# A change to a kernel

A Trainium2 kernel in raw Bass. Each change is traced through the code before it is run; then its result is given, and at the end why.

## The inputs

From the reference program:

~~~python
D_MODEL = 1024
BATCH = 1
SEQ = 256
DEPTH = 2
DEC_BATCH = 8
DEC_SEQ = 1
PAST_LEN = 2048
PAGE_SIZE = 128
N_MIXERS = 2
N_A_LAYERS = (DEPTH + 1) // 2
N_B_LAYERS = DEPTH // 2
CHUNK = 128
GMLP_WIDTH = D_MODEL
GMLP_GROUPS = 8
GMLP_GROUP_DIM = GMLP_WIDTH // GMLP_GROUPS
CONV_WIDTH = 31
CONV_STATE = CONV_WIDTH - 1
N_MEM = 256
XATTN_HEADS = 4
XATTN_HEAD_DIM = D_MODEL // XATTN_HEADS
FFN_DIM = 2816
N_EXPERTS = 8
TOP_K = 2
EXPERT_DIM = 3584
RMS_EPS = 1e-6
LN_EPS = 1e-5
kernel_name = "hybrid_gmlp_conformer_xattn_moe_step"
_drawn_inputs = setup_inputs
def setup_inputs(seed: int = 0) -> dict:
    key = jax.random.key(seed)
    ks = iter(jax.random.split(key, 40))
    def nrm(shape, scale):
        return jax.random.normal(next(ks), shape, jnp.float32) * scale
    def gain(shape):
        return 1.0 + nrm(shape, 0.05)
    d = D_MODEL
    return {
        "x_prompt": nrm((BATCH, SEQ, d), 1.0),
        "x_sample": nrm((DEC_BATCH, DEC_SEQ, d), 1.0),
        "mem_prompt": nrm((BATCH, N_MEM, d), 1.0),
        "cache_mem_k": nrm((DEPTH, DEC_BATCH, N_MEM, XATTN_HEADS, XATTN_HEAD_DIM), 1.0),
        "cache_mem_v": nrm((DEPTH, DEC_BATCH, N_MEM, XATTN_HEADS, XATTN_HEAD_DIM), 1.0),
        "state_conv": nrm((N_B_LAYERS, DEC_BATCH, CONV_STATE, d), 0.5),
        "norm_mix": gain((DEPTH, d)),
        "norm_xattn": gain((DEPTH, d)),
        "norm_ffn": gain((DEPTH, d)),
        "norm_mem": gain((DEPTH, d)),
        "norm_final": gain((d,)),
        "w_xq": nrm((DEPTH, d, d), d ** -0.5),
        "w_xk": nrm((DEPTH, d, d), d ** -0.5),
        "w_xv": nrm((DEPTH, d, d), d ** -0.5),
        "w_xo": nrm((DEPTH, d, d), d ** -0.5),
        "a_w_in": nrm((N_A_LAYERS, d, 2 * GMLP_WIDTH), d ** -0.5),
        "a_ln_g": gain((N_A_LAYERS, GMLP_WIDTH)),
        "a_ln_b": nrm((N_A_LAYERS, GMLP_WIDTH), 0.02),
        "a_w_s": nrm((N_A_LAYERS, GMLP_GROUPS, CHUNK, CHUNK), CHUNK ** -0.5),
        "a_b_s": 1.0 + nrm((N_A_LAYERS, GMLP_GROUPS, CHUNK), 0.1),
        "a_w_out": nrm((N_A_LAYERS, GMLP_WIDTH, d), GMLP_WIDTH ** -0.5),
        "b_w_pw1": nrm((N_B_LAYERS, d, 2 * d), d ** -0.5),
        "b_w_dw": nrm((N_B_LAYERS, CONV_WIDTH, d), CONV_WIDTH ** -0.5),
        "b_b_dw": nrm((N_B_LAYERS, d), 0.02),
        "b_ln_g": gain((N_B_LAYERS, d)),
        "b_ln_b": nrm((N_B_LAYERS, d), 0.02),
        "b_w_pw2": nrm((N_B_LAYERS, d, d), d ** -0.5),
        "ffn_w_gate": nrm((N_A_LAYERS, d, FFN_DIM), d ** -0.5),
        "ffn_w_up": nrm((N_A_LAYERS, d, FFN_DIM), d ** -0.5),
        "ffn_w_down": nrm((N_A_LAYERS, FFN_DIM, d), FFN_DIM ** -0.5),
        "moe_w_router": nrm((N_B_LAYERS, d, N_EXPERTS), d ** -0.5),
        "moe_w_gate": nrm((N_B_LAYERS, N_EXPERTS, d, EXPERT_DIM), d ** -0.5),
        "moe_w_up": nrm((N_B_LAYERS, N_EXPERTS, d, EXPERT_DIM), d ** -0.5),
        "moe_w_down": nrm((N_B_LAYERS, N_EXPERTS, EXPERT_DIM, d), EXPERT_DIM ** -0.5),
    }
def setup_inputs(seed=0):
    import zlib
    import numpy as np
    out = dict(_drawn_inputs(seed))
    spreads = {}
    factors = {'norm_xattn': 2.901, 'a_ln_b': 2.883}
    for name, (base, spread) in spreads.items():
        noise = np.random.default_rng([zlib.crc32(name.encode()), seed]).standard_normal(out[name].shape)
        drawn = base * np.exp(spread * noise) if base else spread * noise
        out[name] = __import__('jax').numpy.asarray(drawn.astype(out[name].dtype))
    for name, factor in factors.items():
        out[name] = (out[name] * factor).astype(out[name].dtype)
    return out
~~~

## The kernel

This version passes the check below. Parts that the changes do not touch are left out, as marked.

~~~python
from contextlib import ExitStack
import concourse.bass as bass
from concourse import mybir
F32 = mybir.dt.float32
F32R = mybir.dt.float32r
I32 = mybir.dt.int32
ALU = mybir.AluOpType
ACT = mybir.ActivationFunctionType
AX = mybir.AxisListType
P = 128
D = 1024
KT = D // P
TP = 256
TS = 8
T = TP + TS
MEM = 256
HEADS = 4
HD = D // HEADS
CHUNK = 128
TAPS = 31
STATE = TAPS - 1
FFN = 2816
FT = FFN // P
EXPERTS = 8
EDIM = 3584
RMS_EPS = 1e-6
LN_EPS = 1e-5
SCALE = float(HD) ** -0.5
RAW = 6
SPLIT = 3
PIECE = 2048
PC = 256
(V_MEM, V_MIX, V_XATT, V_FFN, V_ALNG, V_ALNB, V_BDW, V_BLNG, V_BLNB, V_DW) = (0, 2, 4, 6, 8, 9, 10, 11, 12, 13)
NV = V_DW + TAPS
PE_CONV = (5, 6, 7)
# ... lines 36 to 42 stand in the diff
        for k in range(4):
            out.append((k, j))
        if j >= 3:
            out.append((4, j - 3))
        if j >= SHARED + 5:
            out.append((5, j - 5))
    for j in range(TAPS - 5, TAPS):
        if j >= TAPS - 3:
            out.append((4, j))
        out.append((5, j))
    return out
CONV = conv_units()
EARLY = 4
PE_UNITS = [(k, j) for k in PE_CONV for j in range(PE_TAPS[k])]
def pe_share(o):
    return PE_UNITS[len(PE_UNITS) * o // 8:len(PE_UNITS) * (o + 1) // 8]
EC = 512
CH = EDIM // EC
CAP = 128
# ... lines 62 to 93 left out
        groups.append(g)
    return out, groups, first
PIECES, GROUP, FIRST = dense_pieces()
ND = len(PIECES)
assert ND % RAW == 0 and ND % SPLIT == 0
EP = []
for _c in range(CH):
    EP += [("g", _c, 0), ("g", _c, 1), ("u", _c, 0), ("u", _c, 1)]
    if _c:
        EP += [("d", _c - 1, 0), ("d", _c - 1, 1)]
EP += [("d", CH - 1, 0), ("d", CH - 1, 1)]
NE = len(EP)
assert NE % RAW == 0 and NE % SPLIT == 0
OPEN = 4
TURN = [(0, p) for p in range(OPEN, NE - 2)] + [(1, p) for p in range(OPEN)] + [(0, NE - 2), (0, NE - 1)]
LAST_TURN = [(0, p) for p in range(OPEN, NE)]
PAIRS = 2 * T
ROWS = (P, P, TS)
# ... lines 112 to 118 stand in the diff
    + [("rms_ffn0", 1), ("rms_mix1", 1), ("state_t", 4), ("pconv", len(PE_CONV)), ("ln_a1", 1), ("k_tok1", 4), ("ln_b1", 1), ("c_tok", 4)]
    + [(n + "1", c) for n, c in _ATT] + [("ya", 3), ("route", 1), ("yb", 3), ("pos", 2)]
):
    AUX[_name] = _n
    _n += _count
def job_no(name, j=0):
    kind = name[:-1]
# ... lines 126 to 132 stand in the diff
READ = {n: (KT - 1) * i for i, n in enumerate(["a_out", "o0", "pw2"])}
XN = {n: 8 * i for i, n in enumerate(["mix0", "mixed", "conv"])}
SQ = {n: i + 1 for i, n in enumerate(["mix0", "in_v", "xatt0", "ffn0", "mix1", "xatt1"])}
class Own:
    def __init__(self, eng, chain):
        self.eng, self.chain, self.count, self.waited = eng, chain, 0, 0
    def __call__(self, ins):
        self.count += 1
        return ins.then_inc(self.chain, 1)
    def settle(self, lag=0):
        self.until(self.count - lag)
    def until(self, count):
        if count > self.waited:
            self.waited = count
            self.eng.wait_ge(self.chain, count)
def build_step(nc, ctx, a, out):
    place = [-(-nc.sbuf_base // 32) * 32]
    def at(name, shape, dt, off=None):
# ... lines 151 to 153 left out
        if off is None:
            off = place[0]
            place[0] += -(-size // 32) * 32
        assert off % 32 == 0 and off + size <= nc.sbuf_usable_end, (name, off + size, nc.sbuf_usable_end)
        return nc.alloc_sbuf_tensor_at(name, shape, dt, offset=off)
    def sem(name):
        return ctx.enter_context(nc.semaphore(name))
    raw = at("raw", [P, RAW, PIECE], F32)
    whi = at("whi", [P, SPLIT, PIECE], F32R)
    wlo = at("wlo", [P, SPLIT, PIECE], F32R)
# ... lines 164 to 166 left out
    stat_off = place[0]
    stat = at("stat", [P, 3, T], F32)
    sprob = at("sprob", [P, 2, TS * HEADS], F32)
    pick = at("pick", [P, TS, TS], F32)
# ... lines 171 to 174 left out
    b_off = place[0]
# ... lines 176 to 178 left out
    sq_off = place[0]
    sq = at("sq", [P, KT, T], F32)
    c_off = place[0]
    memT = at("memT", [P, KT, MEM], F32)
    kT = at("kT", [P, KT, MEM], F32)
    vm = at("vm", [P, 2, D], F32)
    e_off = place[0]
# ... lines 186 to 200 left out
    pT = at("pT", [P, 2, HEADS, TP], F32, e_off + 8448)
    qs = at("qs", [TS, D], F32, e_off + 16640)
    kv = at("kv", [P, 3, 2, D], F32, e_off + 20736)
    va = at("va", [P, 2, D], F32, e_off)
    vb = at("vb", [P, 2, D], F32, c_off + 8192)
    vc = at("vc", [P, 2, D], F32, sq_off)
    dq = at("dq", [P, 4, 4, P], F32, e_off + 8448)
    sc = at("sc", [P, 2, TS * HEADS], F32, e_off + 45312)
    att = at("att", [P, 64], F32, e_off + 45568)
    psm = at("psm", [TS * HEADS, MEM], F32, e_off + 45824)
    pr = at("pr", [P, 2, HEADS, MEM], F32, sq_off)
# ... lines 212 to 255 left out
    landed = [sem(f"raw{i}_landed") for i in range(RAW)]
    hi_done, lo_done, piece_done, tile0_done = sem("hi_done"), sem("lo_done"), sem("piece_done"), sem("tile0_done")
    evac = [sem(f"bank{i}_evac") for i in range(4)]
    aux_ready = sem("aux_ready")
    aux_free = [sem(f"aux{i}_free") for i in range(4)]
    act_own, dve_own, pool_own = sem("act_own"), sem("dve_own"), sem("pool_own")
    x_done, xn_done, xh_done, xoh_done, osh_done, mh_done, m_done, sq_done = (
        sem(n) for n in ("x_done", "xn_done", "xh_done", "xoh_done", "osh_done", "mh_done", "m_done", "sq_done"))
    consts, ld_x, ld_rows, ld_ws, ld_misc, ld_state, ld_wr, ld_grow = (
        sem(n) for n in ("consts", "ld_x", "ld_rows", "ld_ws", "ld_misc", "ld_state", "ld_wr", "ld_grow"))
    ld_gain = sem("ld_gain")
    ld_mem = [sem(f"ld_mem{m}") for m in range(2)]
    kv_in = [sem(f"kv{i}_in") for i in range(3)]
    mem_sum, mem_root, mem_n, ws_masked, kst_out, vm_out, stored, eps_set = (
        sem(n) for n in ("mem_sum", "mem_root", "mem_n", "ws_masked", "kst_out", "vm_out", "stored", "eps_set"))
    ah_done, a_done, lnsq_done, lnv_done, conv_done, nmax_done, p_done, snmax_done, sp_done, vused, pad_done = (
        sem(n) for n in ("ah_done", "a_done", "lnsq_done", "lnv_done", "conv_done", "nmax_done", "p_done", "snmax_done",
                         "sp_done", "vused", "pad_done"))
    gate_gap, gate_exp, mask_done, flag_ready, moe_const = (
        sem(n) for n in ("gate_gap", "gate_exp", "mask_done", "flag_ready", "moe_const"))
    t_ready, xt_ready, idx_ready, sca_ready, prep_ready = (
        sem(n) for n in ("t_ready", "xt_ready", "idx_ready", "sca_ready", "prep_ready"))
    tok_stored, xn_ready, xg_in, idx_done, ot_done, scattered, ot_free, zeroed, yl_in, part_added = (
        sem(n) for n in ("tok_stored", "xn_ready", "xg_in", "idx_done", "ot_done", "scattered", "ot_free", "zeroed", "yl_in",
                         "part_added"))
    silu_done, hTh_done, xeh_done, oeh_done = (sem(n) for n in ("silu_done", "hTh_done", "xeh_done", "oeh_done"))
# ... lines 282 to 289 stand in the diff
    y_stored, taps_done = sem("y_stored"), sem("taps_done")
    x_read = sem("x_read")
    fin_start, fin_sum, fin_root, fin_done = (sem(n) for n in ("fin_start", "fin_sum", "fin_root", "fin_done"))
    def by_row_tiles(w):
        return w.rearrange("(t p) n -> p t n", p=P)
    W = {"a_in": by_row_tiles(a["a_w_in"][0]), "a_out": by_row_tiles(a["a_w_out"][0]),
         "gate": by_row_tiles(a["ffn_w_gate"][0]), "up": by_row_tiles(a["ffn_w_up"][0]),
         "down": by_row_tiles(a["ffn_w_down"][0]), "pw1": by_row_tiles(a["b_w_pw1"][0]),
         "pw2": by_row_tiles(a["b_w_pw2"][0])}
    for i in range(2):
        for n in "qkvo":
            W[f"x{n}{i}"] = by_row_tiles(a[f"w_x{n}"][i])
    moe = {"g": a["moe_w_gate"].rearrange("o e (t p) n -> p (o e t) n", p=P),
           "u": a["moe_w_up"].rearrange("o e (t p) n -> p (o e t) n", p=P),
           "d": a["moe_w_down"].rearrange("o e (t p) n -> p (o e t) n", p=P)}
    def moe_source(e, p):
        kind, c, half = EP[p]
        if kind == "d":
            return moe["d"][:, bass.ds(e * (EDIM // P) + 4 * c, 4), half * EC:(half + 1) * EC]
        return moe[kind][:, bass.ds(e * KT + 4 * half, 4), c * EC:(c + 1) * EC]
    def place_no(ps, e, i):
        return ND + ps * (EXPERTS * NE) + e * NE + OPEN + i
    def chunk(ps, e, c):
        return 2 + 7 * EXPERTS * ps + 7 * e + c
    def parts_rows(x):
        return x[0:2 * TP, :].rearrange("(t p k) d -> p t k d", p=P, k=2)
    def tile_ready(n, o):
        return (tile0_done, GROUP[n] + 1) if o == 0 else (piece_done, n + 1)
    def tile_out(n, o):
        return evac[2 * (GROUP[n] % 2) + o], GROUP[n] // 2 + 1
    def stage_out(stage, count):
        return tile_out(FIRST[stage] + count - 1, 1)
    def ring_slot(r):
        return kv[:, r % 3, :, :], (kv_in[r % 3], 16 * (r // 3 + 1))
    def key_slot(i, r):
        return ring_slot(12 * i + r)
# ... lines 326 to 333 stand in the diff
        return tile_out(FIRST[stage] + (k // 2 + 1) * (count // 4) - 1, k % 2)
    def job_out(name, j=0):
        n = job_no(name, j)
        return aux_free[n % 4], n // 4 + 1
    def job_bank(name, j=0):
        return bank[4 + job_no(name, j) % 4]
    def piece_bank(n, o):
        return bank[2 * (GROUP[n] % 2) + o]
    block = ctx.enter_context(nc.Block())
    @block.sync
    def _(sp):
        for m in range(2):
            sp.dma_start(mem_in[:, m, :], a["mem_prompt"][0, m * P:(m + 1) * P, :]).then_inc(ld_mem[m], 16)
        for n, (w, k0, nk, c0, _, _) in enumerate(PIECES):
            if n == 2:
                sp.dma_start(x_in[:, 0:2, :], a["x_prompt"][0].rearrange("(m p) d -> p m d", p=P)).then_inc(ld_x, 16)
                sp.dma_start(x_in[0:TS, 2, :], a["x_sample"].rearrange("b s d -> (b s) d")).then_inc(ld_x, 16)
                sp.dma_start(ws_in[:, :, :], a["a_w_s"][0].rearrange("g t s -> t g s")).then_inc(ld_ws, 16)
            if n >= RAW:
# ... lines 353 to 360 left out
        def run_pass(ps):
            for p in range(OPEN):
                load(ps, 0, p - OPEN, 0, p)
            if isinstance(ps, int) and ps == 0:
                for e in range(EXPERTS - 1):
                    for i, (de, p) in enumerate(TURN):
                        load(ps, e, i, de, p)
            else:
                with sp.Fori(0, EXPERTS - 1) as e:
                    for i, (de, p) in enumerate(TURN):
                        load(ps, e, i, de, p)
        def end_pass(ps):
            for i, (de, p) in enumerate(LAST_TURN):
# ... lines 374 to 393 left out
    def _(pool):
# ... lines 395 to 408 left out
        def store_memory(i, stage):
            pool.wait_ge(*stage_out(f"v{i}", 4))
            pool.dma_start(out["v"][i, 0].rearrange("(m p) h d -> p m (h d)", p=P), vm[:, :, :]).then_inc(vm_out, 16)
            pool.wait_ge(*job_out(f"k_tok{i}", 3))
            pool.dma_start(out["k"][i, 0].rearrange("(m p) h d -> p m (h d)", p=P), stage[:, :, :]).then_inc(kst_out, 16)
        def load_caches(i):
            for r in range(8):
                h, half = r // 2, r % 2
                if r >= 3:
                    pool.wait_ge(*keys_free(i, r - 3))
                dst, (loaded, _) = key_slot(i, r)
                pool.dma_start(dst.rearrange("p m d -> p (m d)").rearrange("p (s m d) -> p s m d", s=4, m=2),
                               a["cache_mem_k"][i, 4 * half:4 * half + 4, :, h, :].rearrange("s (m p) d -> p s m d", p=P))\
                    .then_inc(loaded, 16)
            for s in VALUES:
                if s < 3:
                    pool.wait_ge(*keys_free(i, s + 5))
                elif s < 5:
                    pool.wait_ge(dq_done, 16 * (i + 1))
# ... lines 428 to 438 stand in the diff
        pool.wait_ge(*job_out("v_smp", 1))
        pool.dma_start(out["chunk"].rearrange("l b s d -> (l b s) d"), vs_out[:, :]).then_inc(stored, 16)
        pool.wait_ge(kst_out, 16)
        pool.wait_ge(stored, 16)
        pool.wait_ge(x_done, XW["mixed"] + 8)
        load_caches(0)
        pool.wait_ge(x_done, XW["att0"] + 8)
        own(pool.memset(zeros[:, :, :], 0.0))
        own.settle()
        for t in range(2):
            pool.dma_start(parts_rows(parts_dram)[:, t, :, :], zeros[:, :, :]).then_inc(zeroed, 16)
        pool.dma_start(parts_dram[2 * TP:PAIRS, :].rearrange("(p k) d -> p k d", k=2), zeros[0:TS, :, :]).then_inc(zeroed, 16)
        pool.wait_ge(zeroed, 48)
        pool.wait_ge(piece_done, FIRST["pw1"])
        pool.memset(ce[:, :, 0:STATE], 0.0).then_inc(pad_done, 1)
        for half in range(2):
            src = a["state_conv"][0, 4 * half:4 * half + 4].rearrange("s j d -> (s j) d")
            pool.dma_start(st_in[:, half, :], src).then_inc(ld_state, 16)
# ... lines 457 to 468 left out
        pool.wait_ge(vm_out, 32)
# ... lines 470 to 534 left out
    def _(pe):
        def aux(name, j=0):
            n = job_no(name, j)
            if n >= 4:
                pe.wait_ge(aux_free[n % 4], n // 4)
            return bank[4 + n % 4]
        def product(stage, count, hi, lo, ready=None, tokens_stationary=False, start=0, post=None):
            last_read = FIRST[stage] + 3 if stage in READ else None
            for n in range(FIRST[stage] + start, FIRST[stage] + start + count):
                _, k0, nk, _, opens, closes = PIECES[n]
                g = GROUP[n]
                pe.wait_ge(lo_done, n + 1)
                for o in range(2):
# ... lines 548 to 550 left out
                    for k in range(nk):
                        if ready is not None and n == FIRST[stage] and o == 0:
                            pe.wait_ge(ready[0], ready[1] + k + 1)
                        w_hi = whi[:, n % SPLIT, k * PC:(k + 1) * PC]
                        w_lo = wlo[:, n % SPLIT, k * PC:(k + 1) * PC]
# ... lines 556 to 576 left out
        def channel_sum(job, src, waits, order=range(KT)):
            y = aux(job)
# ... lines 579 to 585 left out
        def turn(dst, src, rows_):
            return pe.transpose(dst, src, ident[0:rows_, 0:rows_])
        pe.wait_ge(consts, 2)
        pe.wait_ge(ld_gain, 16)
        turn(aux("gain")[:, 0:2 * KT], rows[0:2 * KT, 0, :], 2 * KT).then_inc(aux_ready, 1)
        pe.wait_ge(mem_n, 2)
        for j in range(4):
            y = aux("mem_t", j)
# ... lines 594 to 602 left out
        y = aux("vec")
        for t in range(3):
            n_rows = min(P, NV * KT - t * P)
            mm = turn(y[:, t * P:t * P + n_rows], rows[0:n_rows, t, :], n_rows)
        mm.then_inc(aux_ready, 1)
        pe.wait_ge(ld_x, 32)
        for k in range(KT):
            y = aux("x_t", k)
            for m in range(2):
                turn(y[:, m * P:(m + 1) * P], x_in[:, m, k * P:(k + 1) * P], P)
            turn(y[:, TP:T], x_in[0:TS, 2, k * P:(k + 1) * P], TS).then_inc(aux_ready, 1)
        pe.wait_ge(ld_ws, 16)
        for j in range(2):
            y = aux("ws_t", j)
            for gg in range(4):
                mm = turn(y[:, gg * P:(gg + 1) * P], ws_in[:, 4 * j + gg, :], P)
            mm.then_inc(aux_ready, 1)
        pe.matmul(aux("ws_0")[:, 0:KT], ones[0:1, :], ws_in[0:1, :, 0], start=True, stop=True).then_inc(aux_ready, 1)
        conv_bank = {}
        def conv_share(n):
            for k, j in pe_share(n - FIRST["k1"]):
                u = PE_UNITS.index((k, j))
                if j == 0:
                    pe.wait_ge(glu_done, KT)
                    conv_bank[k] = aux("pconv", PE_CONV.index(k))
# ... lines 628 to 631 left out
        def keys_turned(i):
            pe.wait_ge(*stage_out(f"k{i}", 4))
            for j in range(4):
                y = aux(f"k_tok{i}", j)
                m, half = j // 2, j % 2
                for kk in range(4):
                    mm = turn(y[:, kk * P:(kk + 1) * P], kT[:, 4 * half + kk, m * P:(m + 1) * P], P)
# ... lines 639 to 650 left out
        def samples_turned():
            for j in range(2):
                y = aux("v_smp", j)
                for kk in range(4):
                    mm = turn(y[0:TS, kk * P:(kk + 1) * P], vT[:, 4 * j + kk, TP:T], P)
                mm.then_inc(aux_ready, 1)
        for j in range(4):
            y = aux("v_tok", j)
            c, half = j % 2, j // 2
            pe.wait_ge(lnv_done, 4 * half + 4)
            for kk in range(4):
                mm = turn(y[:, kk * P:(kk + 1) * P], vT[:, 4 * half + kk, c * CHUNK:(c + 1) * CHUNK], P)
# ... lines 663 to 666 left out
        for j in range(4):
            y = aux("mixed", j)
# ... lines 669 to 681 left out
        def attention(i):
            def spread(h):
                for jj in range(4):
                    j = 4 * h + jj
                    y = aux(f"q_bc{i}", j)
                    pe.wait_ge(dq_done, 16 * i + j + 1)
                    pe.matmul(y[:, :], ones[:, :], dq[:, jj, :, :].rearrange("p b n -> p (b n)"),
                              start=True, stop=True).then_inc(aux_ready, 1)
            def scores(j):
                y = aux(f"scores{i}", j)
# ... lines 692 to 700 left out
            for h in range(HEADS - 1):
                product(f"q{i}", 1, x_hi, x_lo, start=h + 1)
                spread(h)
            pe.wait_ge(*tile_out(FIRST[f"q{i}"] + 1, 1))
            scores(0)
            scores(1)
            pe.wait_ge(*stage_out(f"q{i}", 4))
            scores(2)
            scores(3)
            spread(HEADS - 1)
            for j in range(4):
                tt, mt = j // 2, j % 2
                y = aux(f"p_t{i}", j)
                pe.wait_ge(p_done, 4 * i + tt + 3)
                for h in range(HEADS):
                    mm = turn(y[:, h * P:(h + 1) * P], pr[:, tt, h, mt * P:(mt + 1) * P], P)
                mm.then_inc(aux_ready, 1)
            pe.wait_ge(*job_out(f"q_bc{i}", 15))
            y = aux(f"s_t{i}")
            for mt in range(2):
# ... lines 721 to 727 stand in the diff
                    for mt in range(2):
# ... lines 729 to 751 stand in the diff
            for k in range(KT):
                mm = turn(y[:, k * TS:(k + 1) * TS], qs[:, k * P:(k + 1) * P], TS)
            mm.then_inc(aux_ready, 1)
            if i == 0:
                product("o0", 4, x_hi, x_lo, (x_done, XW["att0"]))
        attention(0)
        normed_product("gate_up", 22, "ffn0")
        for start in range(3):
            pe.wait_ge(a_done, min(FT, KT * (start + 1)))
            product("down", 1, ah[:, :, :], al[:, :, :], start=start)
        product("down", 9, ah[:, :, :], al[:, :, :], start=3)
        normed_product("pw1", 8, "mix1")
        pe.wait_ge(ld_state, 32)
        for j in range(4):
            y = aux("state_t", j)
            half, kq = j // 2, j % 2
            for kk in range(4):
                mm = turn(y[:, kk * 120:(kk + 1) * 120], st_in[:, half, (4 * kq + kk) * P:(4 * kq + kk + 1) * P], 4 * STATE)
# ... lines 770 to 776 left out
        for j in range(4):
            y = aux("c_tok", j)
            for kk in range(4):
                k = 4 * (j % 2) + kk
                if j < 2:
                    mm = turn(y[0:STATE, kk * P:(kk + 1) * P], ce[:, k, TP:TP + STATE], P)
                else:
                    mm = turn(y[0:TS, kk * P:(kk + 1) * P], se[:, k, :, STATE], P)
# ... lines 785 to 788 left out
        def residual_turned(name, half):
            for tt, n_rows in TT:
                y = aux(name, tt)
                for kk in range(4):
                    k = 4 * half + kk
                    pe.wait_ge(*residual_out("o1", 4, k))
                    mm = turn(y[0:n_rows, kk * P:(kk + 1) * P], hT[:, k, tt * P:tt * P + n_rows], P)
# ... lines 796 to 807 left out
        route = aux("route")
# ... lines 809 to 815 left out
        y = aux("pos", 0)
# ... lines 817 to 823 left out
        y = aux("pos", 1)
# ... lines 825 to 837 left out
        def tokens_turned(ps, e, half, dst=XB):
# ... lines 839 to 841 left out
            for k in range(4):
                mm = turn(dst[:, k * P:(k + 1) * P], xg[:, (4 * half + k) * P:(4 * half + k + 1) * P], P)
# ... lines 844 to 855 left out
        def transposes(ps, e, c, side):
            pe.wait_ge(h_done, chunk(ps, e, c) + 1)
            pe.wait_ge(hTl_done, chunk(ps, e, c))
            for k in range(4):
                mm = turn(TB[:, k * P:(k + 1) * P], hb[:, side, k * P:(k + 1) * P], P)
            mm.then_inc(t_ready, 1)
        def piece(ps, e, i, de, p, slot, last=False):
# ... lines 863 to 878 left out
            if half == 0:
# ... lines 880 to 883 left out
                elif kind == "u":
# ... lines 885 to 889 left out
            elif opens and kind == "g":
                pe.wait_ge(xel_done, 2 * (8 * ps + x) + 2)
            y = {"g": G[side], "u": U[side], "d": ACC[half]}[kind]
            n = (OPEN + i) % SPLIT
# ... lines 894 to 906 left out
        def expert(ps, e, slot):
            for i, (de, p) in enumerate(TURN):
                piece(ps, e, i, de, p, slot)
        def last_expert(ps):
            e = EXPERTS - 1
            for i, (de, p) in enumerate(LAST_TURN):
                piece(ps, e, i, de, p, e % 2, last=True)
            for j, dst in enumerate((XB, TB, ACC[0], ACC[1], G[1], U[1])):
# ... lines 915 to 950 left out
    def _(act):
# ... lines 952 to 954 left out
        def split(n):
            act.wait_ge(landed[n % RAW], 16 * (n // RAW + 1))
            if n >= SPLIT:
                act.wait_ge(piece_done, n - SPLIT + 1)
            w = width(n)
            act.activation(whi[:, n % SPLIT, 0:w], raw[:, n % RAW, 0:w], ACT.Copy).then_inc(hi_done, 1)
        def pieces(stage, count, post=None, start=0, tail=None):
            for n in range(FIRST[stage] + start, FIRST[stage] + start + count):
                if post is not None:
                    post(n)
                if tail is not None and n == FIRST[stage] + start + count - 1:
                    tail()
                split(n + SPLIT)
        def job_copy(name, j, dst, rows_=P, cols=512):
            act.wait_ge(aux_ready, job_no(name, j) + 1)
            act.activation(dst, job_bank(name, j)[0:rows_, 0:cols], ACT.Copy).then_inc(job_out(name, j)[0], 1)
        def root(job, slot, eps):
            act.wait_ge(aux_ready, AUX[job] + 1)
# ... lines 973 to 978 left out
        def residual_hi(row, before, count, after):
            for k in range(KT):
                if before in READ and k < KT - 1:
                    act.wait_ge(x_read, READ[before] + k + 1)
                elif before in READ:
                    act.wait_ge(piece_done, FIRST[after])
                act.wait_ge(*residual_out(before, count, k))
                act.activation(xh[:, k, :], hT[:, k, :], ACT.Copy, scale=vecs[:, k, row:row + 1]).then_inc(xh_done, 1)
        def normed_pieces(stage, count, tag, post=None):
            pieces(stage, 1)
            root("rms_" + tag, 0, eps_r)
            if post is not None:
                post(FIRST[stage])
# ... lines 992 to 1010 left out
        split(0)
        act.wait_ge(*job_out("gain"))
        for k in range(KT):
            act.wait_ge(aux_ready, AUX["mem_t"] + k // 2 + 1)
            act.activation(mh[:, k, :], job_bank("mem_t", k // 2)[:, (k % 2) * MEM:(k % 2 + 1) * MEM], ACT.Copy,
                           scale=vecs[:, k, V_MEM:V_MEM + 1]).then_inc(mh_done, 1)
        split(1)
# ... lines 1018 to 1020 left out
        split(2)
# ... lines 1022 to 1026 left out
        def values(i):
            def post(n):
                for o in range(2):
                    act.wait_ge(*tile_ready(n, o))
                    c = PIECES[n][3]
                    act.activation(vm[:, o, c:c + PC], piece_bank(n, o)[:, 0:PC], ACT.Copy).then_inc(tile_out(n, o)[0], 1)
# ... lines 1033 to 1038 left out
        act.wait_ge(piece_done, FIRST["in_v"])
# ... lines 1040 to 1059 left out
        gelu_u(FIRST["in_u"] + 3)
        feed("mixed")
        split(FIRST["in_u"] + 3 + SPLIT)
        def samples_out(n):
            if n == FIRST["a_out"]:
# ... lines 1065 to 1067 left out
        def attention(i):
            def spread_rows(n):
                h = n - FIRST[f"q{i}"]
                if h == 0:
                    act.wait_ge(qs_done, 2 * (i + 1))
                else:
                    act.wait_ge(*tile_out(n, 1))
                for jj in range(4):
                    j = 4 * h + jj
                    if h > 0:
                        act.wait_ge(aux_ready, job_no(f"q_bc{i}", j - 4) + 1)
# ... lines 1079 to 1082 left out
                    ins.then_inc(dq_done, 1)
            normed_pieces(f"q{i}", 1, f"xatt{i}", spread_rows)
            for h in range(1, HEADS):
                pieces(f"q{i}", 1, start=h)
                spread_rows(FIRST[f"q{i}"] + h)
# ... lines 1088 to 1101 left out
                                         scale=att[:, 24 + 4 * tt + h:25 + 4 * tt + h])
                ins.then_inc(p_done, 1)
            for j in range(3):
                exponent(j)
            divide(0)
            exponent(3)
            for j in range(1, 4):
                divide(j)
            for j in range(4):
                job_copy(f"p_t{i}", j, pT[:, j % 2, :, (j // 2) * P:(j // 2 + 1) * P])
            act.wait_ge(snmax_done, i + 1)
            n32 = TS * HEADS
            act.activation(psm[:, :], job_bank(f"s_t{i}")[0:n32, 0:MEM], ACT.Exp, bias=att[0:n32, 33:34], scale=SCALE,
                           accum_out=att[0:n32, 34:35]).then_inc(job_out(f"s_t{i}")[0], 1)
            def scaled_values(first, last):
                for s in VALUES[first:last]:
                    place, loaded = value_slot(i, s)
                    act.wait_ge(*loaded)
                    for h in range(HEADS):
# ... lines 1121 to 1135 stand in the diff
        pieces("o0", 4, tail=lambda: residual_hi(V_FFN, "o0", 4, "gate_up"))
        def gated(func, split_h):
            def post(n):
                c = (n - FIRST["gate_up" if split_h else "pw1"]) // 2
                gate = (n - FIRST["gate_up"]) % 2 == 0
                for o in range(2):
                    slot = 2 * (c % 2) + o
                    if gate:
                        act.wait_ge(*tile_out(n, o))
                        act.activation(sg[:, slot, :], sg[:, slot, :], func).then_inc(gate_done, 1)
                    elif split_h:
                        act.wait_ge(af_done, 2 * c + o + 1)
                        act.activation(ah[:, 2 * c + o, :], af[:, slot, :], ACT.Copy).then_inc(ah_done, 1)
            return post
        normed_pieces("gate_up", 22, "ffn0", gated(ACT.Silu, True))
        pieces("down", 12, tail=lambda: residual_hi(V_MIX + 1, "down", 12, "pw1"))
        glu_gate = gated(ACT.Sigmoid, False)
        def diag_free(u):
            k, j = PE_UNITS[u]
            q = PE_CONV.index(k)
            return (aux_ready, AUX["pconv"] + q + 1) if j == PE_TAPS[k] - 1 else (diag_used, u - q + 1)
        def diags(n):
            for k, j in pe_share(n - FIRST["k1"]):
# ... lines 1159 to 1163 left out
                if j == PE_TAPS[k] - 1:
                    q = PE_CONV.index(k)
                    act.wait_ge(aux_ready, AUX["pconv"] + q + 1)
                    act.activation(cv[:, k, 0:TP], job_bank("pconv", q)[:, 0:TP], ACT.Identity,
                                   bias=vecs[:, k, V_BDW:V_BDW + 1]).then_inc(job_out("pconv", q)[0], 1)
        def memory_first(n):
            if n == FIRST["k1"] - 1:
                act.wait_ge(piece_done, FIRST["k1"])
# ... lines 1172 to 1174 left out
        for j in range(4):
            half, kq = j // 2, j % 2
            act.wait_ge(aux_ready, AUX["state_t"] + j + 1)
# ... lines 1178 to 1186 left out
        act.wait_ge(vm_out, 16)
# ... lines 1188 to 1210 left out
        def squares(name, half):
            for tt, n_rows in enumerate(ROWS):
# ... lines 1213 to 1217 left out
        for tt, n_rows in enumerate(ROWS):
# ... lines 1219 to 1225 left out
        def split_moe(ps, e, i):
            n = OPEN + i
            act.wait_ge(landed[n % RAW], 16 * (ND // RAW + ps * (EXPERTS * NE // RAW) + e * (NE // RAW) + n // RAW + 1))
            act.wait_ge(piece_done, place_no(ps, e, i) - SPLIT + 1)
            act.activation(whi[:, n % SPLIT, :], raw[:, n % RAW, :], ACT.Copy).then_inc(hi_done, 1)
# ... lines 1231 to 1237 left out
        def piece(ps, e, i, de, p, slot, last=False):
# ... lines 1239 to 1251 left out
            if not last or i + SPLIT < len(LAST_TURN):
                split_moe(ps, e, i + SPLIT)
        def expert(ps, e, slot):
            for i, (de, p) in enumerate(TURN):
# ... lines 1256 to 1260 left out
        def last_expert(ps):
            e = EXPERTS - 1
            for i, (de, p) in enumerate(LAST_TURN):
# ... lines 1264 to 1271 left out
        def run_pass(ps):
            if not (isinstance(ps, int) and ps == 0):
                for n in range(SPLIT):
# ... lines 1275 to 1287 left out
        def finish(added):
            for tt, n_rows in enumerate(ROWS):
# ... lines 1290 to 1309 left out
    def _(dve):
# ... lines 1311 to 1313 left out
        def split(n):
            dve.wait_ge(hi_done, n + 1)
            w = width(n)
            dve.tensor_tensor(wlo[:, n % SPLIT, 0:w], raw[:, n % RAW, 0:w], whi[:, n % SPLIT, 0:w].bitcast(F32),
                              ALU.subtract).then_inc(lo_done, 1)
        def pieces(stage, count, post=None, start=0, tail=None):
            for n in range(FIRST[stage] + start, FIRST[stage] + start + count):
                if post is not None:
                    post(n)
                if tail is not None and n == FIRST[stage] + start + count - 1:
                    tail(n)
                split(n + SPLIT)
        def job_copy(name, j, dst, rows_=P, cols=512):
            dve.wait_ge(aux_ready, job_no(name, j) + 1)
# ... lines 1328 to 1335 left out
        def add_residual(n):
            if not PIECES[n][5]:
                return
            if n == ND - 1:
                for tt, n_rows in enumerate(ROWS):
# ... lines 1341 to 1346 left out
            if f < KT - 1 and n < FIRST["o1"]:
# ... lines 1348 to 1379 left out
        def residual_pieces(stage, count, row, tag):
            pieces(stage, count, lambda n: add_residual(n) if n < FIRST[stage] + count - 1 else None, tail=residual_lo(row, tag))
# ... lines 1382 to 1417 left out
        def layer_norm_a(job, x):
            dve.wait_ge(aux_ready, AUX[job] + 1)
# ... lines 1420 to 1438 left out
        own(dve.memset(pick[:, :, :], 0.0))
        own.settle()
        own(dve.memset(pick[:, :, :].rearrange("p s t -> p (s t)")[:, 0:TS * TS:TS + 1], 1.0))
# ... lines 1442 to 1447 left out
        dve.wait_ge(aux_ready, AUX["gain"] + 1)
# ... lines 1449 to 1456 left out
        split(0)
# ... lines 1458 to 1463 left out
        split(1)
        dve.wait_ge(aux_ready, AUX["vec"] + 1)
# ... lines 1466 to 1472 left out
        split(2)
# ... lines 1474 to 1481 left out
        def add_v(n):
            o = n - FIRST["in_v"]
# ... lines 1484 to 1507 left out
        for j in range(5):
            if j < 4:
                dve.wait_ge(aux_ready, AUX["mixed"] + j + 1)
# ... lines 1511 to 1523 left out
        split(FIRST["in_u"] + 3 + SPLIT)
        residual_pieces("a_out", 4, V_XATT, "xatt0")
        def attention(i):
# ... lines 1527 to 1531 left out
            def sample_scores(h, first=0, last=4):
                for quarter in range(first, last):
                    half, jj = quarter // 2, quarter % 2
                    keys, loaded = key_slot(i, 2 * h + half)
                    keys = keys.rearrange("p m d -> p (m d)").rearrange("p (s m d) -> p s m d", s=4, m=2)
                    dve.wait_ge(*loaded)
                    j = 4 * h + 2 * half + jj
                    dve.wait_ge(aux_ready, job_no(f"q_bc{i}", j) + 1)
                    for s2 in range(2):
                        s = 4 * half + 2 * jj + s2
                        for mt in range(2):
                            k = keys[:, 2 * jj + s2, mt, :]
                            ins = dve.tensor_tensor_reduce(k, k, job_bank(f"q_bc{i}", j)[:, s2 * HD:(s2 + 1) * HD],
                                                           1.0, 0.0, ALU.mult, ALU.add,
                                                           sc[:, mt, s * HEADS + h:s * HEADS + h + 1])
                    ins.then_inc(job_out(f"q_bc{i}", j)[0], 1)
            def largest(j):
                hh, tt = j // 2, j % 2
                c = 4 * tt + 2 * hh
                dve.wait_ge(aux_ready, job_no(f"scores{i}", j) + 1)
# ... lines 1552 to 1555 left out
            n = FIRST[f"q{i}"]
# ... lines 1557 to 1561 left out
            for o in range(2):
                dve.wait_ge(*tile_ready(n, o))
                dve.tensor_tensor(qT[:, o, TP:T], piece_bank(n, o)[:, TP:T], stat[:, 1, TP:T], ALU.mult).then_inc(qs_done, 1)
# ... lines 1565 to 1567 left out
            for h in range(HEADS):
                n = FIRST[f"q{i}"] + h
# ... lines 1570 to 1573 left out
                if h < HEADS - 1:
                    split(n + SPLIT)
# ... lines 1576 to 1585 left out
            sample_scores(HEADS - 1, 0, 1)
            inverse_sum(2)
            inverse_sum(3)
            sample_scores(HEADS - 1, 1)
            n32 = TS * HEADS
            dve.wait_ge(aux_ready, AUX[f"s_t{i}"] + 1)
            own(dve.tensor_reduce(att[0:n32, 32:33], job_bank(f"s_t{i}")[0:n32, 0:MEM], AX.X, ALU.max))
            own.settle()
            dve.tensor_scalar(att[0:n32, 33:34], att[0:n32, 32:33], -SCALE, None, ALU.mult).then_inc(snmax_done, 1)
            dve.wait_ge(*job_out(f"s_t{i}"))
            own(dve.reciprocal(att[0:n32, 35:36], att[0:n32, 34:35]))
            own.settle()
            dve.tensor_scalar(psm[:, :], psm[:, :], att[0:n32, 35:36], None, ALU.mult).then_inc(sp_done, 1)
            dve.wait_ge(aux_ready, AUX[f"ps_t{i}"] + 1)
            for mt in range(2):
                ins = dve.tensor_copy(sprob[:, mt, :], job_bank(f"ps_t{i}")[:, mt * n32:(mt + 1) * n32])
            ins.then_inc(job_out(f"ps_t{i}")[0], 1)
            def weighted_values(first, last):
                for m in range(first, last):
                    s = VALUES[m]
                    place, _ = value_slot(i, s)
                    dve.wait_ge(v_scaled, TS * i + m + 1)
                    for h in range(HEADS):
                        v = place[:, :, h * HD:(h + 1) * HD]
                        ins = dve.scalar_tensor_tensor(out=v[:, 0, :], in0=v[:, 1, :], scalar=sprob[:, 1, s * HEADS + h:s * HEADS + h + 1],
# ... lines 1611 to 1629 stand in the diff
            for o in range(2):
                dve.wait_ge(*tile_ready(n, o))
                dve.tensor_tensor(dst[:, 2 * (c % 2) + o, :], piece_bank(n, o)[:, 0:T], stat[:, 1, :], ALU.mult)\
                    .then_inc(tile_out(n, o)[0], 1)
        def gated(n):
            c = (n - FIRST["gate_up"]) // 2
            if (n - FIRST["gate_up"]) % 2 == 0:
                if c >= 2:
                    dve.wait_ge(af_done, 2 * c - 2)
                scaled_out(n, c, sg)
                return
            if c >= 2:
                dve.wait_ge(a_done, 2 * c - 2)
            scaled_out(n, c, af)
            for o in range(2):
                slot = 2 * (c % 2) + o
                dve.wait_ge(gate_done, 2 * c + o + 1)
                dve.wait_ge(*tile_out(n, o))
                dve.tensor_tensor(af[:, slot, :], sg[:, slot, :], af[:, slot, :], ALU.mult).then_inc(af_done, 1)
# ... lines 1649 to 1655 left out
        def glu(n):
            c = (n - FIRST["pw1"]) // 2
            if (n - FIRST["pw1"]) % 2 == 0:
# ... lines 1659 to 1683 left out
        def glu_post(n):
            if n == FIRST["k1"] - 1:
                memory_lo(1, xh, xl, x_done)
            glu(n)
            o = n - FIRST["pw1"]
# ... lines 1689 to 1702 left out
        def with_conv(n):
            o, left = n - FIRST["k1"], len(CONV) - 5 * EARLY
# ... lines 1705 to 1725 left out
        dve.wait_ge(aux_ready, AUX["route"] + 1)
# ... lines 1727 to 1755 left out
        split(ND - 1 + SPLIT)
# ... lines 1757 to 1764 left out
        dve.wait_ge(aux_ready, AUX["pos"] + 1)
# ... lines 1766 to 1775 left out
        def split_moe(ps, e, i):
            n = OPEN + i
            dve.wait_ge(hi_done, place_no(ps, e, i) + 1)
            dve.tensor_tensor(wlo[:, n % SPLIT, :], raw[:, n % RAW, :], whi[:, n % SPLIT, :].bitcast(F32),
                              ALU.subtract).then_inc(lo_done, 1)
        def build_sf(column):
            for tt, n_rows in enumerate(ROWS):
# ... lines 1783 to 1811 left out
        def gates():
            dve.wait_ge(aux_ready, AUX["pos"] + 2)
# ... lines 1814 to 1837 left out
        def piece(ps, e, i, de, p, slot, last=False):
# ... lines 1839 to 1850 left out
            if kind == "g" and half == 0 and de == 0 and not opens:
# ... lines 1852 to 1856 left out
                elif c == 1:
                    build_sf(e + 1)
                elif c == 3:
                    slots_out(ps, e + 1, 1 - slot)
                elif c == 4:
                    tokens_normed(ps, e + 1, 1 - slot)
                elif c in (5, 6):
                    tokens_lo(ps, e + 1, c - 5, 1 - slot)
            if not last or i + SPLIT < len(LAST_TURN):
                split_moe(ps, e, i + SPLIT)
        def expert(ps, e, slot):
            for i, (de, p) in enumerate(TURN):
                piece(ps, e, i, de, p, slot)
        def last_expert(ps):
            e = EXPERTS - 1
            for i, (de, p) in enumerate(LAST_TURN):
# ... lines 1873 to 1879 left out
            for j, src in enumerate((XB, TB, ACC[0], ACC[1], G[1], U[1])):
# ... lines 1881 to 1884 left out
        def run_pass(ps):
            if not (isinstance(ps, int) and ps == 0):
# ... lines 1887 to 1890 left out
                for n in range(SPLIT):
# ... lines 1892 to 1914 left out
        def finish(added):
            dve.wait_ge(y_added, added + 6)
            dve.wait_ge(ld_grow, 16)
            for tt, n_rows in enumerate(ROWS):
# ... lines 1919 to 1941 left out
_OUT = [("y", (1, TP, D)), ("ys", (TS, 1, D)), ("k", (2, 1, MEM, HEADS, HD)), ("v", (2, 1, MEM, HEADS, HD)),
        ("conv_p", (1, 1, STATE, D)), ("conv_s", (1, TS, STATE, D)), ("chunk", (1, TS, 1, D))]
def kernel(**inputs):
# ... lines 1945 to 1957 left out
    return tuple(r.results[0]["out_" + name] for name, _ in _OUT)
~~~

## The check

Each version is built for the chip and then run in the instruction-level simulator with its race detector on. The run must end, and the outputs must be finite and agree with the reference within bounds. A version can fail by a data race, a semaphore race, a deadlock, NaN or inf, wrong values, a read of memory that it has not written, or a refusal by the build. The simulator fills memory that was never written with NaN and refuses most reads of bytes that still belong to an earlier tile.

## Change 1, to the kernel above

~~~diff
--- before.py
+++ after.py
@@ -36,7 +36,7 @@
 SHARED = 11
 PE_TAPS = {5: SHARED, 6: TAPS, 7: TAPS}
 DIAGS = 8
-VALUES = (0, 3, 4, 1, 2, 5, 6, 7)
+VALUES = (0, 3, 4, 1, 2, 5, 7, 6)
 def conv_units():
     out = []
     for j in range(TAPS):
@@ -112,7 +112,7 @@
 SCATTER = ((0, 0), (1, 0), (2, 0), (0, 1), (1, 1), (2, 1))
 AUX, _n = {}, 0
 _ATT = [("rms_xatt", 1), ("q_bc", 12), ("scores", 4), ("q_bd", 4), ("p_t", 4), ("s_t", 1), ("o_a", 1), ("ps_t", 1),
-        ("o_b", 3), ("s_o", 2), ("os_t", 1)]
+        ("o_b", 1), ("s_o", 2), ("o_c", 2), ("os_t", 1)]
 for _name, _count in (
     [("gain", 1), ("mem_t", 4), ("vec", 1), ("x_t", 8), ("ws_t", 2), ("ws_0", 1), ("rms_mix0", 1), ("k_tok0", 4), ("ln_a0", 1), ("ln_b0", 1),
      ("v_tok", 4), ("mixed", 4), ("v_smp", 2)] + [(n + "0", c) for n, c in _ATT]
@@ -126,7 +126,7 @@
     if kind == "q_bc" and j >= 12:
         return AUX["q_bd" + name[-1]] + j - 12
     if kind == "o_t":
-        return AUX["o_b" + name[-1]] + j - 1 if j else AUX["o_a" + name[-1]]
+        return AUX[("o_a", "o_b", "o_c", "o_c")[j] + name[-1]] + (j == 3)
     return AUX[name] + j
 XW = {n: 8 * i for i, n in enumerate(["mix0", "mixed", "xatt0", "att0", "ffn0", "mix1", "mem1", "conv", "xatt1", "att1"])}
 FEED = {n: 8 * i for i, n in enumerate(["mix0", "mixed", "xatt0", "ffn0", "mix1", "conv", "xatt1"])}
@@ -282,8 +282,8 @@
     h_done, hTl_done, xel_done, oel_done, y_added, sf_built, prep_done, pos_moved = (
         sem(n) for n in ("h_done", "hTl_done", "xel_done", "oel_done", "y_added", "sf_built", "prep_done", "pos_moved"))
     ld_frow, wr_scaled, tok_sum, tok_root = (sem(n) for n in ("ld_frow", "wr_scaled", "tok_sum", "tok_root"))
-    v_scaled, v_summed, va_in, vb_in, vc_in, vd_in, dq_done, qs_done = (
-        sem(n) for n in ("v_scaled", "v_summed", "va_in", "vb_in", "vc_in", "vd_in", "dq_done", "qs_done"))
+    v_scaled, v_summed, va_in, vb_in, vc_in, dq_done, qs_done = (
+        sem(n) for n in ("v_scaled", "v_summed", "va_in", "vb_in", "vc_in", "dq_done", "qs_done"))
     samples_done, lnx_done, rsum_done, lnm_done = sem("samples_done"), sem("lnx_done"), sem("rsum_done"), sem("lnm_done")
     gate_done, af_done, glu_done, diag_done, diag_used = (
         sem(n) for n in ("gate_done", "af_done", "glu_done", "diag_done", "diag_used"))
@@ -326,8 +326,10 @@
     def keys_free(i, r):
         return job_out(f"q_bc{i}", 4 * (r // 2) + 2 * (r % 2) + 1)
     def value_slot(i, s):
-        if 3 <= s <= 6:
-            place, loaded = ((va, va_in), (vb, vb_in), (vc, vc_in), (vm, vd_in))[s - 3]
+        if s in (3, 6):
+            return va[:, :, :], (va_in, 16 * (2 * i + s // 3))
+        if s in (4, 5):
+            place, loaded = ((vb, vb_in), (vc, vc_in))[s - 4]
             return place[:, :, :], (loaded, 16 * (i + 1))
         return ring_slot(12 * i + 8 + (0, 1, 2, 7).index(s))
     def residual_out(stage, count, k):
@@ -428,11 +430,8 @@
                     pool.wait_ge(aux_ready, job_no(f"scores{i}", 3) + 1)
                 elif s == 5:
                     pool.wait_ge(aux_ready, job_no(f"p_t{i}", 3) + 1)
-                elif s == 6:
-                    pool.wait_ge(vm_out, 16 * (i + 1))
-                    pool.wait_ge(aux_ready, job_no(f"o_t{i}", 3) + 1)
                 else:
-                    pool.wait_ge(vused, (TS - 1) * i + 1)
+                    pool.wait_ge(vused, (TS - 1) * i + (1 if s == 7 else 2))
                 dst, (loaded, _) = value_slot(i, s)
                 pool.dma_start(dst, a["cache_mem_v"][i, s].rearrange("(m p) h d -> p m (h d)", p=P)).then_inc(loaded, 16)
         store_memory(0, kst)
@@ -721,7 +720,7 @@
                 mm = turn(y[0:TS * HEADS, mt * P:(mt + 1) * P], sc[:, mt, :], P)
             mm.then_inc(aux_ready, 1)
             pe.wait_ge(*job_out(f"p_t{i}", 3))
-            for j in range(4):
+            def outputs(j):
                 y = aux(f"o_t{i}", j)
                 for ff in range(2):
                     f = 2 * j + ff
@@ -729,23 +728,28 @@
                         mm = pe.matmul(y[:, ff * TP:(ff + 1) * TP], vm[:, mt, f * P:(f + 1) * P], pT[:, mt, f // 2, :],
                                        start=(ff == 0 and mt == 0), stop=(mt == 1), skip_group_check=True)
                 mm.then_inc(aux_ready, 1)
-                if j == 0:
-                    y = aux(f"ps_t{i}")
-                    pe.wait_ge(sp_done, i + 1)
-                    for mt in range(2):
-                        mm = turn(y[:, mt * 32:(mt + 1) * 32], psm[:, mt * P:(mt + 1) * P], TS * HEADS)
-                    mm.then_inc(aux_ready, 1)
-            y = [aux(f"s_o{i}", 0), aux(f"s_o{i}", 1)]
-            for m, s in enumerate(VALUES):
-                v, _ = value_slot(i, s)
-                pe.wait_ge(v_summed, TS * i + m + 1)
-                for c in range(2):
-                    mm = pe.matmul(y[c][0:TS, :], pick[:, s, :], v[:, 0, c * 512:(c + 1) * 512],
-                                   start=(m == 0), stop=(m == TS - 1))
-                    if m == TS - 1:
-                        mm.then_inc(aux_ready, 1)
-                if m < TS - 1:
-                    mm.then_inc(vused, 1)
+            def sample_sums(y):
+                for m, s in enumerate(VALUES):
+                    v, _ = value_slot(i, s)
+                    pe.wait_ge(v_summed, TS * i + m + 1)
+                    for c in range(2):
+                        mm = pe.matmul(y[c][0:TS, :], pick[:, s, :], v[:, 0, c * 512:(c + 1) * 512],
+                                       start=(m == 0), stop=(m == TS - 1))
+                        if m == TS - 1:
+                            mm.then_inc(aux_ready, 1)
+                    if m < TS - 1:
+                        mm.then_inc(vused, 1)
+            outputs(0)
+            y = aux(f"ps_t{i}")
+            pe.wait_ge(sp_done, i + 1)
+            for mt in range(2):
+                mm = turn(y[:, mt * 32:(mt + 1) * 32], psm[:, mt * P:(mt + 1) * P], TS * HEADS)
+            mm.then_inc(aux_ready, 1)
+            outputs(1)
+            sums = [aux(f"s_o{i}", 0), aux(f"s_o{i}", 1)]
+            outputs(2)
+            sample_sums(sums)
+            outputs(3)
             y = aux(f"os_t{i}")
             pe.wait_ge(*job_out(f"s_o{i}", 0))
             pe.wait_ge(*job_out(f"s_o{i}", 1))
@@ -1121,15 +1125,18 @@
                         v = place[:, 0, h * HD:(h + 1) * HD]
                         ins = act.activation(v, v, ACT.Copy, scale=sprob[:, 0, s * HEADS + h:s * HEADS + h + 1])
                     ins.then_inc(v_scaled, 1)
-            for j in range(4):
+            def outputs_hi(j):
                 act.wait_ge(aux_ready, job_no(f"o_t{i}", j) + 1)
                 act.activation(xh[:, 2 * j:2 * j + 2, 0:TP],
                                job_bank(f"o_t{i}", j)[:, :].rearrange("p (f t) -> p f t", f=2), ACT.Copy).then_inc(xoh_done, 1)
+            for j in range(3):
+                outputs_hi(j)
                 if j == 0:
                     act.wait_ge(*job_out(f"ps_t{i}"))
                 scaled_values(j, j + 1)
-            scaled_values(4, TS)
+            scaled_values(3, TS)
             job_copy(f"s_o{i}", 1, qs[:, 512:D], TS)
+            outputs_hi(3)
             act.wait_ge(*job_out(f"os_t{i}"))
             act.activation(xh[:, :, TP:T], os8[:, :, :], ACT.Copy).then_inc(osh_done, 1)
         attention(0)
@@ -1611,19 +1618,22 @@
                                                        in1=v[:, 0, :], op0=ALU.mult, op1=ALU.add)
                     ins.then_inc(v_summed, 1)
             dve.wait_ge(*job_out(f"ps_t{i}"))
-            for j in range(4):
+            def outputs_lo(j):
                 dve.wait_ge(xoh_done, 4 * i + j + 1)
                 dve.tensor_tensor(xl[:, 2 * j:2 * j + 2, 0:TP], job_bank(f"o_t{i}", j)[:, :].rearrange("p (f t) -> p f t", f=2),
                                   xh[:, 2 * j:2 * j + 2, 0:TP].bitcast(F32), ALU.subtract).then_inc(job_out(f"o_t{i}", j)[0], 1)
+            for j in range(3):
+                outputs_lo(j)
                 weighted_values(j, j + 1)
-            split(FIRST[f"q{i}"] + HEADS - 1 + SPLIT)
-            weighted_values(4, TS)
+            weighted_values(3, TS)
             job_copy(f"s_o{i}", 0, qs[:, 0:512], TS)
             job_copy(f"os_t{i}", 0, os8[:, :, :].rearrange("p k s -> p (k s)"), P, KT * TS)
+            outputs_lo(3)
             dve.wait_ge(osh_done, i + 1)
             dve.wait_ge(*job_out(f"o_t{i}", 3))
             for k in range(KT):
                 dve.tensor_tensor(xl[:, k, TP:T], os8[:, k, :], xh[:, k, TP:T].bitcast(F32), ALU.subtract).then_inc(x_done, 1)
+            split(FIRST[f"q{i}"] + HEADS - 1 + SPLIT)
         attention(0)
         residual_pieces("o0", 4, V_FFN, "ffn0")
         def scaled_out(n, c, dst):
~~~

### Trace

1. The diff, hunk by hunk.
   - `VALUES`: the last two samples swap, giving (0,3,4,1,2,5,7,6).
   - `_ATT`: `o_b` 3→1, and a new `o_c` of 2 after `s_o`. This touches aux job numbers, PSUM banks 4-7, `aux_ready` and `aux_free`.
   - `job_no`: maps `o_t` j=0..3 to o_a, o_b, o_c, o_c+1.
   - Semaphore `vd_in` is removed.
   - `value_slot`: s=6 moves from `vm` to `va`, sharing `va_in`.
   - Pool `load_caches`: the s=6 branch (`vm_out`, `o_t` 3) goes; s=6 now waits on `vused`.
   - PE: `outputs(j)` and `sample_sums(y)` are split out and issued as outputs 0, ps_t, outputs 1, two `aux` calls for s_o, outputs 2, sums, outputs 3.
   - ACT: `outputs_hi(3)` moves after the `s_o` 1 copy.
   - DVE: `outputs_lo(3)` moves after the `os_t` copy, and the last `split` moves to the end.

2. Job numbers for i=0. The jobs before `_ATT` count 1+4+1+8+2+1+1+4+1+1+4+4+2 = 34. Within `_ATT`: rms_xatt 34, q_bc 35-46, scores 47-50, q_bd 51-54, p_t 55-58, s_t 59, o_a 60, ps_t 61, o_b 62, s_o 63-64, o_c 65-66, os_t 67. The old table had o_b 62-64, s_o 65-66, os_t 67. The total is unchanged, so later jobs keep their numbers. `job_no("o_t0", 2)` is 65 and `job_no("o_t0", 3)` is 65 + True = 66.

3. Value ring and `va_in`. For s=7, `(0, 1, 2, 7).index(7)` = 3, so r=11 and the slot is 11 % 3 = 2, the slot of s=0 (r=8). Pool waits `vused` ≥ 1, and PE gives that after m=0, which is s=0. For s=6 the place is `va`, last held by s=3 at m=1, and the wait is `vused` ≥ 2, given after m=1. For i=1 the waits are 7+1 and 7+2, since each layer gives 7 increments. Do the two `va` loads share a count that one could fill for the other? `va_in` targets are 16 (s=3) and 32 (s=6) for i=0, then 48 and 64. The s=6 load is issued only after PE has read s=3, which follows its scaling and its completed load, so the two are never in flight together within a layer. This closes.

4. `vm` is no longer overwritten by sample 6, so `outputs(3)` may read it after the sums. No name `vd_in` remains in the printed lines. Closed for `vm`.

5. Bank availability on PE, `aux` with n ≥ 4 waiting `aux_free[n % 4] ≥ n // 4`:
   - o_t 0 (60) needs job 56 freed, p_t 1, copied by ACT.
   - ps_t (61) needs 57.
   - o_t 1 (62) needs 58.
   - s_o 0 (63) needs 59, s_t, freed by the ACT Exp.
   - s_o 1 (64) needs 60, o_t 0, freed by `outputs_lo(0)`.
   - o_t 2 (65) needs 61, ps_t, freed by the DVE copy.
   
   All of these can be met. PE therefore reaches `outputs(2)` and issues it.

6. Does the `aux_ready` count still match job order? Consumers wait for `job_no(...) + 1`, so increments must come in job-number order. PE's `aux` calls are in order (63, 64, 65), but the increments are not. The s_o increments sit inside `sample_sums`, under `if m == TS - 1`. The sequence for i=0 is:
   - `outputs(0)`: count 61.
   - ps_t: 62.
   - `outputs(1)`: 63.
   - the two `aux("s_o…")` calls: no increment.
   - `outputs(2)`: 64.
   - s_o c=0 at m=7: 65.
   - s_o c=1 at m=7: 66.
   - `outputs(3)`: 67.

   ACT's `outputs_hi(2)` runs `act.wait_ge(aux_ready, job_no(f"o_t{i}", j) + 1)` = 66. The count stays at 64 until the last sample's matmuls. Step 7 follows what those need.

7. Each engine is run from there.
   - ACT: `outputs_hi(0)` waits 61, met; `scaled_values(0, 1)`; `outputs_hi(1)` waits 63, met; `scaled_values(1, 2)`. `v_scaled` is 2 and `xoh_done` is 2. Then `outputs_hi(2)` waits for 66.
   - DVE: `outputs_lo(0)` and `weighted_values(0, 1)`; `outputs_lo(1)` and `weighted_values(1, 2)`. `v_summed` is 2. Then `outputs_lo(2)` runs `dve.wait_ge(xoh_done, 4 * i + j + 1)` = 3, which only ACT's `outputs_hi(2)` gives.
   - PE in `sample_sums`: m=0 waits `v_summed` ≥ 1, met; m=1 waits 2, met; m=2 waits 3. That third increment comes from `weighted_values(2, 3)`, behind `outputs_lo(2)` on DVE. It also needs `v_scaled` 3 from `scaled_values(2, 3)`, behind `outputs_hi(2)` on ACT.

   The cycle is ACT on PE's `aux_ready` 66, PE on DVE's `v_summed` 3, and DVE on ACT's `xoh_done` 3. Could anything else raise `aux_ready` from 64? Its printed increments are all on PE, whose next ones lie past m=2. No load breaks the cycle either: Pool can fill slots for s=7 and s=6 once `vused` is 2, but Pool raises neither `v_summed` nor `xoh_done`. The Trainium skill's page Debugging Trainium Hangs lists an unsatisfiable set of semaphore waits as a usual cause of a kernel hang, and this is one.

8. The early side of the miscount: DVE's `job_copy(f"s_o{i}", 0, …)` waits 64, which `outputs(2)` already meets. DVE would reach that copy only after `weighted_values(3, TS)`, beyond the block in step 7. ACT's s_o 1 copy waits 65, which the c=0 matmul meets, and it too lies beyond the block. Both waits name the wrong increment, but neither is reached.

9. Remaining places. The DVE `split(FIRST[q]+6)` now follows the `x_done` increments. PE needs its `lo_done` only in `product("o0", …)`, after os_t, so nothing earlier on PE waits for it. After `outputs(3)`, os_t (67) needs job 63 freed by the s_o 0 copy, and DVE copies s_o 0 before os_t. PE issues `outputs(3)` before os_t, with job 62's bank freed by `outputs_lo(1)`, so moving `outputs_lo(3)` last makes no further cycle. `xh` columns 0:TP and TP:T are disjoint, so the moved `outputs_hi(3)` does not touch the `osh_done` write.

10. Is any race met before the stop? `vused` orders the reloads of slot 2 and `va`, as step 3 shows. Bank reuse up to job 65 is ordered by `aux_free`. No earlier conflict appears in the printed lines. The out-of-order `aux_ready` increments make a cycle that holds on every schedule, in the first `attention(0)`. The forecast is a deadlock, with ACT at 66, DVE at `xoh_done` 3 and PE at `v_summed` 3. The wrong-increment waits of step 8 rank below it because they come after the stop.

Verdict before the run: it deadlocks (chance of passing: 2 in 100).

### Result

The version deadlocked.

~~~text
DeadlockException: Deadlock detected!
simulate(): machine quiescent with 65 timeline(s) still parked — deadlock:
  core 0 I-1563: parked on SemWait { wait: SyncWait { sync_type: semaphore, id: 122, ant_name: Some("x_done"), wait_mode: sem_ge_imm, wait_value: Some(32), wait_reg: None }, receive_overhead_ns: 35 }
  core 0 I-15920: parked on SemWait { wait: SyncWait { sync_type: semaphore, id: 114, ant_name: Some("aux_ready"), wait_mode: sem_ge_imm, wait_value: Some(66), wait_reg: None }, receive_overhead_ns: 8 }
[cut]
~~~

## Trying a fix

Steps 6 and 7 found this: the printed `aux_ready` 66 is ACT's wait for `o_t0` 2. The `x_done` 32 wait follows from it, and the rest is cut. Job numbers must follow increment order, which also mends the waits of step 8.

~~~diff
--- before.py
+++ after.py
@@ -113,5 +113,5 @@
 AUX, _n = {}, 0
 _ATT = [("rms_xatt", 1), ("q_bc", 12), ("scores", 4), ("q_bd", 4), ("p_t", 4), ("s_t", 1), ("o_a", 1), ("ps_t", 1),
-        ("o_b", 1), ("s_o", 2), ("o_c", 2), ("os_t", 1)]
+        ("o_b", 2), ("s_o", 2), ("o_c", 1), ("os_t", 1)]
 for _name, _count in (
     [("gain", 1), ("mem_t", 4), ("vec", 1), ("x_t", 8), ("ws_t", 2), ("ws_0", 1), ("rms_mix0", 1), ("k_tok0", 4), ("ln_a0", 1), ("ln_b0", 1),
@@ -127,5 +127,5 @@
         return AUX["q_bd" + name[-1]] + j - 12
     if kind == "o_t":
-        return AUX[("o_a", "o_b", "o_c", "o_c")[j] + name[-1]] + (j == 3)
+        return AUX[("o_a", "o_b", "o_b", "o_c")[j] + name[-1]] + (j == 2)
     return AUX[name] + j
 XW = {n: 8 * i for i, n in enumerate(["mix0", "mixed", "xatt0", "att0", "ffn0", "mix1", "mem1", "conv", "xatt1", "att1"])}
@@ -747,6 +747,6 @@
             mm.then_inc(aux_ready, 1)
             outputs(1)
+            outputs(2)
             sums = [aux(f"s_o{i}", 0), aux(f"s_o{i}", 1)]
-            outputs(2)
             sample_sums(sums)
             outputs(3)
~~~

In layer 0 `outputs(2)` becomes job 63, the sums 64 and 65, `outputs(3)` 66 and `os_t` 67, the order of the increments. Their banks wait for jobs 59 to 63, all freed earlier without the sums' results. The total stays the same, so later jobs keep their numbers. The remaining risk is a left-out reuse of `vm` or `va` that relied on Pool's removed `vm_out` wait. The closed order makes a pass likely. Chance of passing: 84 in 100.

The patched version passed the check.

The pass confirms that the table order now matches PE's increments, and that the guessed reuse of `vm` or `va` in left-out lines showed no fault; the patched version was not run on a chip. It cures the fault and gives up no part of the change: `outputs(3)` still follows the sums. The same two table edits mend the `s_o` copies. The swap of `sums` and `outputs(2)` was not tested alone, so its need is not proven.

## Why change 1 failed

Rule, from the code: `aux_ready` is one running count, and a consumer waits for `job_no(...) + 1`, so PE must increment in job-number order; taking a bank with `aux` does not increment. Before the change all four `o_t` jobs were numbered and issued ahead of `s_o`, which kept the two orders equal. A chip would hang too, because the semaphore waits themselves cannot be met.

The trace in hindsight. The forecast was right. Steps 6 and 7 decided it, and both hold: the increment order, then the cycle of the three engines. Step 7's statement about `aux_ready` rests on printed increments only.

Step 8's second fault, the `s_o` copies that wait 64 and 65 on the wrong increments, lies beyond the stop and was not reached. The patched version does not have it: those waits become 65 and 66, met by the `s_o` increments themselves.

Steps 3, 4 and 9 concern lines that the patched version keeps, and its pass settles their doubts for the simulator. One detail of step 9 changes there: the bank for `os_t` is freed by `outputs_lo(2)`, since job 63 is now `o_t` 2.

To carry over. When a change reorders or renumbers jobs that share one counting semaphore, list the increments in the order the producer issues them and compare each with its job number, since taking a bank early does not increment. Where they differ, follow what the producer needs before the missing increments.
